# A change to a kernel

A Trainium2 kernel in Tile. Each change is traced through the code before it is run; then its result is given, and at the end why.

## The inputs

From the reference program:

~~~python
D_MODEL = 1024
BATCH = 1
SEQ = 1024
DEPTH = 2
GRID_W = 64
CTX_LEN = 256
HEAD_DIM = 64
A_HEADS = 8
A_KV_HEADS = 2
B_HEADS = 8
NB_KH_MAX = 8
NB_KW = 16
C_HEADS = 16
C_KV_HEADS = 2
C_WINDOW = 128
Q_BLOCK = 128
D_FF = 2816
CONV_W = 3
ROPE_THETA = 10000.0
LN_EPS = 1e-5
RMS_EPS = 1e-6
NEG = -1e30
DN_ALPHA = (2 * DEPTH) ** 0.25
DN_BETA = (8 * DEPTH) ** -0.25
N_EVEN = (DEPTH + 1) // 2
N_ODD = DEPTH // 2
A_Q = A_HEADS * HEAD_DIM
A_KV = A_KV_HEADS * HEAD_DIM
B_W = B_HEADS * HEAD_DIM
EVEN_IN = A_Q + 2 * A_KV + 3 * B_W
EVEN_MIX = A_Q + B_W
C_Q = C_HEADS * HEAD_DIM
C_KV = C_KV_HEADS * HEAD_DIM
ODD_IN = C_Q + 2 * C_KV
ODD_MIX = C_Q
kernel_name = 'hybrid_dit_gqa_natten_swa_convffn'
_drawn_inputs = setup_inputs
def setup_inputs(seed: int = 0) -> dict:
    key = jax.random.key(seed)
    ks = jax.random.split(key, 24)
    nrm = jax.random.normal
    f32 = jnp.float32
    return {
        'x': nrm(ks[0], (BATCH, SEQ, D_MODEL), f32),
        'c': nrm(ks[1], (BATCH, D_MODEL), f32),
        'ctx': nrm(ks[2], (BATCH, CTX_LEN, D_MODEL), f32),
        'c_ctx': nrm(ks[3], (D_MODEL,), f32),
        'ada_w': nrm(ks[4], (DEPTH, D_MODEL, 6 * D_MODEL), f32) * (0.5 * D_MODEL ** -0.5),
        'ada_b': nrm(ks[5], (DEPTH, 6 * D_MODEL), f32) * 0.02,
        'ln_g': 1.0 + 0.02 * nrm(ks[6], (DEPTH, 2, D_MODEL), f32),
        'ln_b': 0.02 * nrm(ks[7], (DEPTH, 2, D_MODEL), f32),
        'ev_w_in': nrm(ks[8], (N_EVEN, D_MODEL, EVEN_IN), f32) * D_MODEL ** -0.5,
        'ev_w_out': nrm(ks[9], (N_EVEN, EVEN_MIX, D_MODEL), f32) * (EVEN_MIX ** -0.5 * DN_BETA),
        'ev_q_gain': 1.0 + 0.02 * nrm(ks[10], (N_EVEN, HEAD_DIM), f32),
        'ev_k_gain': 1.0 + 0.02 * nrm(ks[11], (N_EVEN, HEAD_DIM), f32),
        'ev_rpb': 0.5 * nrm(ks[12], (N_EVEN, B_HEADS, 2 * NB_KH_MAX - 1, 2 * NB_KW - 1), f32),
        'od_w_in': nrm(ks[13], (N_ODD, D_MODEL, ODD_IN), f32) * D_MODEL ** -0.5,
        'od_w_out': nrm(ks[14], (N_ODD, ODD_MIX, D_MODEL), f32) * (ODD_MIX ** -0.5 * DN_BETA),
        'od_sink': nrm(ks[15], (N_ODD, C_HEADS), f32),
        'ffn_w_up': nrm(ks[16], (DEPTH, D_MODEL, 2 * D_FF), f32) * D_MODEL ** -0.5,
        'ffn_conv_w': nrm(ks[17], (DEPTH, CONV_W, 2 * D_FF), f32) * CONV_W ** -0.5,
        'ffn_conv_b': 0.02 * nrm(ks[18], (DEPTH, 2 * D_FF), f32),
        'ffn_w_down': nrm(ks[19], (DEPTH, D_FF, D_MODEL), f32) * (D_FF ** -0.5 * DN_BETA),
    }
def setup_inputs(seed=0):
    import zlib
    import numpy as np
    out = dict(_drawn_inputs(seed))
    spreads = {}
    factors = {'ctx': 5.948,
     'ada_b': 6.028,
     'ev_q_gain': 8.0,
     'ev_k_gain': 8.0,
     'ev_rpb': 42.631,
     'od_sink': 42.365,
     'ffn_conv_b': 8.0}
    for name, (base, spread) in spreads.items():
        noise = np.random.default_rng([zlib.crc32(name.encode()), seed]).standard_normal(out[name].shape)
        drawn = base * np.exp(spread * noise) if base else spread * noise
        out[name] = __import__('jax').numpy.asarray(drawn.astype(out[name].dtype))
    for name, factor in factors.items():
        out[name] = (out[name] * factor).astype(out[name].dtype)
    return out
~~~

## The kernel

This version passes the check below. Parts that the changes do not touch are left out, as marked.

~~~python
import math
from contextlib import ExitStack
import concourse.bass as bass
import concourse.tile as tile
from concourse import mybir
from concourse.masks import make_identity
from concourse._compat import with_exitstack
F = mybir.dt.float32
R = mybir.dt.float32r
AF = mybir.ActivationFunctionType
ALU = mybir.AluOpType
AX = mybir.AxisListType
PSUM = bass.MemoryType.PSUM
D = 1024
KT = 8
NLAT = 8
# ... lines 17 to 28 left out
def f32(ap):
    return ap.bitcast(F)
class Kern:
    def __init__(self, ctx, tc, io, upto=99, dbg=None):
        self.ctx, self.tc, self.nc, self.io = ctx, tc, tc.nc, io
        self.upto, self.dbg = upto, dbg or {}
        self.n = 0
# ... lines 36 to 38 left out
    def pool(self, name, bufs=1, side=None, space=None):
# ... lines 40 to 42 left out
        return self.tc.tile_pool(
            name=self.nm(name), bufs=bufs, side=side, reuse_waits="tile", **kw
        )
    def t(self, pool, shape, tag, dt=F, bufs=None):
        kw = {} if bufs is None else {"bufs": bufs}
        return pool.tile(shape, dt, tag=tag, name=self.nm(tag), **kw)
# ... lines 49 to 59 left out
        self.ident = self.t(cst, [128, 128], "ident")
# ... lines 61 to 74 left out
        for nm, sh in (
            ("qA", [4, 128, 2, TALL]), ("kA", [1, 128, 2, TALL]), ("vA", [TALL, 2, HD]),
            ("qB", [4, 128, 2, TALL]), ("kB", [4, 128, 2, TALL]), ("vB", [TALL, 8, HD]),
            ("yT0", [D, TALL]), ("x1", [TLAT, D]), ("x1c", [TCTX, D]),
            ("xnc", [TCTX, D]), ("x2", [TLAT, D]), ("ada", [2, 2, 6, D]), ("adp", [6, 128, D]),
            ("qC0", [4, 128, 2, TLAT]), ("qC1", [4, 128, 2, TLAT]), ("kC", [1, 128, 2, TALL]), ("vC", [TALL, 2, HD]),
# ... lines 81 to 110 left out
    def cols_late(self, tp, ppool, rows, tag, pool=None, bufs=1):
# ... lines 112 to 125 left out
    def cols(self, tp, ppool, rows, tag, pool=None, bufs=1):
# ... lines 127 to 181 left out
    def ada_items(self, tp, bank, jobs, W=256, nraw=1, nacc=2):
# ... lines 183 to 254 left out
        ps = bank()
# ... lines 256 to 278 left out
        ps = bank()
# ... lines 280 to 288 left out
        rows = [self.row128(lg), self.row128(lb)]
# ... lines 290 to 303 left out
    def stats(self, st, s6):
        nc = self.nc
        mv = self.t(st, [128, 2], "mv", bufs=3)
        nc.vector.bn_aggr(mv, s6.rearrange("p a b -> p (a b)"))
        rs = self.t(st, [128, 1], "rs", bufs=3)
        nc.gpsimd.tensor_scalar(rs, mv[:, 1:2], LN_EPS, 1.0, ALU.add, ALU.mult)
        nc.gpsimd.tensor_tensor(rs, rs, self.mhalf[:, :1], ALU.pow)
        return mv, rs
    def ln(self, st, z, s6, both):
        nc = self.nc
        mv, rs = self.stats(st, s6)
        n = 512 if both else D
        if both:
            nm = self.t(st, [128, 1], "nm")
# ... lines 318 to 322 left out
    def build_hT(self, st, pp, xn, ab, hi, lo, bufs=2, tags=("tr", "tr"), eng=None,
                 qs=(0, 1)):
        nc = self.nc
        for q in qs:
            ps = self.t(pp, [128, 512], tags[q]).rearrange("p (j t) -> p j t", j=4)
            for j in range(4):
                k = 4 * q + j
                nc.tensor.transpose(
                    ps[:, j, :], xn[:, k * 128 : (k + 1) * 128], self.ident
                )
            sg = self.t(st, [128, 4, 128], "hst", bufs=bufs)
            for j in range(4):
                k = 4 * q + j
                nc.scalar.activation(
                    sg[:, j, :], ps[:, j, :], AF.Identity,
                    bias=ab[:, 1, k : k + 1], scale=ab[:, 0, k : k + 1],
                )
            h, l, s = hi[:, 4 * q : 4 * q + 4], lo[:, 4 * q : 4 * q + 4], sg
            nc.vector.tensor_copy(h, s)
            (eng or nc.gpsimd).tensor_sub(l, s, f32(h))
    def mm3(self, ps, lh, ll, rh, rl, first, last):
        nc = self.nc
        nc.tensor.matmul(ps, lh, rh, start=first, stop=False)
        nc.tensor.matmul(ps, lh, rl, start=False, stop=False)
        nc.tensor.matmul(ps, ll, rh, start=False, stop=last)
    def prod_tok(self, pp, hT, t, ws, n):
        hi, lo, o = hT(t)
        ps = self.t(pp, [128, 512], "mm")
# ... lines 351 to 388 left out
    def hi_lo(self, st, ps, m, n, tag, scale=None):
# ... lines 390 to 399 left out
    def put_T(self, st, pp, src, nh, dst, t, scale=None):
        nc = self.nc
        m = nh // 2
        ps = self.t(pp, [128, 4, 128], "tr")
# ... lines 404 to 413 left out
    def l0_project(self):
# ... lines 415 to 417 left out
        H = [
# ... lines 419 to 423 left out
        xs = io["x"].rearrange("(r s c) d -> s r c d", r=16, s=8, c=8)
# ... lines 425 to 443 left out
        st = e1.enter_context(self.pool("st"))
# ... lines 445 to 452 left out
        def group(i, k):
# ... lines 454 to 459 left out
            nc.scalar.activation(
                sg[:, :n], ps[:, :n], AF.Identity,
                bias=m0[:, 0, k, v : v + 1], scale=m0[:, 1, k, v : v + 1],
            )
            hi = H[i][0][:, k].rearrange("p (j t) -> p j t", t=128)
            lo = H[i][1][:, k].rearrange("p (j t) -> p j t", t=128)
# ... lines 466 to 476 left out
        for nm, g in (("q", gq), ("k", gk)):
# ... lines 478 to 537 left out
        late = []
# ... lines 539 to 666 left out
    def smax1(self, sp, P, n, negm, nsink=None):
# ... lines 668 to 677 left out
    def pipeline(self, slices):
        fifo, late, pend = [], [], []
# ... lines 680 to 684 left out
        def take(pop, chunk, keep):
            flush(keep)
            n = 0
            while fifo and pop > 0:
# ... lines 689 to 691 left out
                w, first, last, bank = fifo.pop(0)
# ... lines 693 to 726 left out
    def pv4_banks(self, tp, pt, O, P, cols, vv, vts, dst, sp, queue):
        nc = self.nc
        m = len(cols)
        def bank(i):
# ... lines 731 to 739 left out
            def late():
                for a in range(2):
                    nc.tensor.matmul(
                        O[a * HD : (a + 1) * HD], vv[:, vts[i], :],
                        pT[:, a * 256 : (a + 1) * 256], start=(i == 0), stop=(i == m - 1),
                        skip_group_check=True,
                    )
                if i == m - 1:
                    y = self.t(sp, [128, 2, 128], "y", bufs=3)
                    nc.scalar.copy(y.rearrange("p a b -> p (a b)"), O)
                    queue.dma_start(dst, y)
            return late
        return [(1, i == 0, i == m - 1, lambda i=i: bank(i)) for i in range(m)]
    def pv2_banks(self, tp, pt, box, o, po, P, cols, v_of, vts, first, last, done):
        nc = self.nc
        m = len(cols)
        def bank(i):
# ... lines 757 to 767 left out
            def late():
                if i == 0 and first:
                    box["O"] = self.t(po, [128, 512], "pv")
                O = box["O"][:, o : o + 128]
                for x in range(n):
                    for a in range(2):
                        s = 2 * x + a
                        nc.tensor.matmul(
                            O[a * HD : (a + 1) * HD], v_of(a, vts[i + x]),
                            pT[:, s * 128 : (s + 1) * 128],
                            start=(i + x == 0), stop=(i + x == m - 1),
                            skip_group_check=True,
                        )
                if i + 2 >= m and last:
                    done()
# ... lines 783 to 789 left out
    def attn_ab(self):
        with ExitStack() as es:
            Pp = es.enter_context(self.pool("aP", bufs=8, side="right"))
            tp = es.enter_context(self.pool("aT", bufs=9, side="right"))
            sp = es.enter_context(self.pool("asm", bufs=2, side="right"))
# ... lines 795 to 800 left out
            sb, first, bias = self.slices_b(pools, es, eb)
# ... lines 802 to 808 left out
    def groups_a(self, pools):
        nc, d = self.nc, self.d
        Pp, tp, sp, ps, pt, po = pools
        kp, qp = self.ak, self.aq
        if True:
            kvs, qb = {}, {}
            def group(kv, t, first):
# ... lines 816 to 828 left out
                def ctx_part():
                    kk = kvs[kv][0]
                    qs = qb[kv, t - t % 2]
# ... lines 832 to 852 left out
                def lat_part(j):
                    kk = kvs[kv][0]
                    qs = qb[kv, t - t % 2]
# ... lines 856 to 898 left out
    def slices_b(self, pools, es, eb):
        nc, d, io = self.nc, self.d, self.io
        Pp, tp, sp, ps, pt, po = pools
# ... lines 902 to 935 left out
        def bias(j, a):
# ... lines 937 to 946 left out
        def unit(j, gs, box):
            kk, qs = hd[j]["k"], hd[j]["q"]
# ... lines 949 to 969 left out
            lo, hi = max(g - 1, 0), min(g + 2, NLAT)
# ... lines 971 to 988 left out
        def banks(j, gs, box):
# ... lines 990 to 1007 left out
            lo, hi = max(g - 1, 0), min(g + 2, NLAT)
# ... lines 1009 to 1083 left out
    def out_project(self, w_out, yT, order, xsrc, gate_of, finish, st, wx, pp,
# ... lines 1085 to 1100 left out
        for t in order:
# ... lines 1102 to 1120 left out
            s6 = self.t(st, [128, 2, 6], "s6", bufs=3)
# ... lines 1122 to 1146 left out
    def open_h2(self, name, n, side="right", off=0, pad=0):
# ... lines 1148 to 1150 left out
    def l0_out(self, h2l, h2c, pu):
        nc, io, d = self.nc, self.io, self.d
        with ExitStack() as es:
# ... lines 1154 to 1167 left out
            xs = io["x"].rearrange("(r s c) d -> s r c d", r=16, s=8, c=8)
# ... lines 1169 to 1173 left out
            def finish(t, xn):
                if t < NLAT:
                    self.build_B(st, pt, xn, self.m1[0], h2l, t, d["T0"], nc.gpsimd)
                    dst = xd[t]
                else:
                    o = slice((t - 8) * 128, (t - 7) * 128)
                    hi, lo = (v[:, :, o] for v in h2c)
                    self.build_hT(st, pt, xn, self.m1[1], hi, lo, bufs=3)
                    dst = d["x1c"][o, :]
                nc.gpsimd.dma_start(dst, xn)
            def first_up():
                W = self.early = {}
# ... lines 1186 to 1207 left out
    def ctx_up(self, pu, ws, h):
        T = h[0].shape[2]
        ps = self.t(pu, [128, 2, T], "u")
# ... lines 1211 to 1217 left out
    def ffn(self, pu0, h, xsrc, gate_row, norm, W, dT, finish):
        nc, io = self.nc, self.io
        T = h[0].shape[2]
        nt = T // 128
        NP = NF // 2
# ... lines 1223 to 1229 left out
        with ExitStack() as es, self.tc.manual_schedule(engines=every):
# ... lines 1231 to 1235 left out
            pd = es.enter_context(self.pool("fd", space=PSUM))
# ... lines 1237 to 1240 left out
            u, rows, raws, gts, wd, gb, make = W["u"], {}, {}, {}, {}, [], {}
            def row(f):
                rows[f] = self.t(raw, [128, D], "raw")
                nc.sync.dma_start(rows[f], dn[:, f, :])
# ... lines 1245 to 1261 left out
            for f in range(1, NP + 2):
# ... lines 1263 to 1283 left out
                new = []
# ... lines 1285 to 1333 left out
    def build_B(self, st, pp, xn, ab, B, t, dT, queue):
# ... lines 1335 to 1338 left out
        for q in range(2):
# ... lines 1340 to 1346 left out
            for j in range(4):
                k = 4 * q + j
                nc.scalar.activation(
                    s[:, j, :], ps[:, j, :], AF.Identity,
                    bias=ab[:, 1, k : k + 1], scale=ab[:, 0, k : k + 1],
# ... lines 1352 to 1368 left out
    def build_B1(self, st, pp, xn, ab, B, t, dT):
# ... lines 1370 to 1373 left out
        for q in range(2):
# ... lines 1375 to 1381 left out
            for j in range(4):
                k = 4 * q + j
                nc.scalar.activation(
                    s[:, j, :], ps[:, j, :], AF.Identity,
                    bias=ab[:, 1, k : k + 1], scale=ab[:, 0, k : k + 1],
# ... lines 1387 to 1430 left out
    def first_parts(self, l):
        def f():
            W = self.all_parts(self.up_raws(l, 0))
            self.early = (W, self.up_raws(l, 1))
# ... lines 1435 to 1443 left out
    def up_parts(self, raws):
# ... lines 1445 to 1448 left out
        def half(i, v):
# ... lines 1450 to 1481 left out
    def load_T(self, tp, stage, dT, m, off):
        nc = self.nc
        h, lo = (self.at(tp, (4, 512), f"T{m}{x}", o, o) for x, o in (("h", off), ("l", 0)))
        rs = [stage(c) for c in range(2)]
        n, J = dT.shape[2], dT.shape[4]
        part = [(0, 0, n // 2), (1, n // 2, n - 1), (1, n - 1, n)]
        def rows(c, a, b):
            if J == 128 and b == n:
                return self.tlast[m].unsqueeze(1)
            r = rs[c].rearrange("p a k j -> p (a k j)").rearrange(
                "p (t k j) -> p t k j", k=4, j=J
            )
            return r[:, a - c * n // 2 : b - c * n // 2]
# ... lines 1495 to 1503 left out
    def ffn2(self, l, B, hps, T, dT, xsrc, gate_row, view, begin, finish, norm, jobs=(),
# ... lines 1505 to 1507 left out
        NP = NF // 2
        E = mybir.EngineType
        every = {E.PE, E.Activation, E.DVE, E.Pool, E.SP}
        with ExitStack() as es:
# ... lines 1512 to 1552 left out
            def sides(cv, u, f):
                n = TLAT - 1
                for o, i, x in ((1, 0, 0), (0, 1, 2)):
                    nc.vector.scalar_tensor_tensor(
                        cv[:, o : o + n], u[:, i : i + n], cc[x][:, f : f + 1],
                        cv[:, o : o + n], ALU.mult, ALU.add,
                    )
            class conv:
                def __init__(s, ua, ug, p):
                    s.u, s.p = (ua, ug), p
# ... lines 1563 to 1575 left out
            class none:
# ... lines 1577 to 1579 left out
            if pre:
                W = early[0][0]
# ... lines 1582 to 1692 left out
        with ExitStack() as es, self.tc.manual_schedule(engines=every):
            zp = es.enter_context(self.pool("fz"))
            gp[0] = es.enter_context(self.pool("fgs", bufs=2 * last + 2 - len(share[1])))
            pd = es.enter_context(self.pool("fd", space=PSUM))
            z = [self.t(zp, [128, D], f"z{t}") for t in range(NLAT)]
            s6 = [self.t(zp, [128, 2, 6], f"s6{t}") for t in range(NLAT)]
            gate = self.t(zp, [128, D], "gate")
            def mm(i, t, ps):
                w, x = ga[i][t // 4], wd[i]
                c = slice((t % 4) * 128, (t % 4) * 128 + 128)
                self.mm3(ps, w[:, 0, c], w[:, 1, c], x[:, 0], x[:, 1],
                         i % NP == 0, i % NP == NP - 1)
            def add(n, t, tt):
                s = slice(n * 512, (n + 1) * 512)
                nc.vector.tensor_add(z[t][:, s], z[t][:, s], tt)
                nc.vector.bn_stats(s6[t][:, n], z[t][:, s])
            es2 = ExitStack()
            rp[:] = [es2.enter_context(self.pool("fr", bufs=6, side="right"))]
            with ExitStack() as e2:
                tp = e2.enter_context(self.pool("ft", side="right"))
                gb = [self.t(tp, [128, D], f"gb{x}") for x in range(2)]
                def rows(t):
                    nc.sync.dma_start(z[t], xsrc(t))
                def scale(t):
                    nc.vector.tensor_mul(z[t], z[t], gb[0])
                    nc.vector.tensor_add(z[t], z[t], gb[1])
                bank = [self.t(pd, [128, 512], f"d{t}") for t in range(NLAT)]
                side = self.ada_ahead(tp, jobs[10:], nc.gpsimd)
                tts = []
                for i in range(NP):
                    for j in range(4 if i == 0 else i + last, i + last + 1):
                        load(j)
                    if i == 1:
                        for x, row in zip(gb, norm):
                            self.bcast(x, row)
                        self.bcast(gate, gate_row)
                    if 2 <= i < 2 + NLAT:
                        rows(i - 2)
                    for t in range(NLAT):
                        mm(i, t, bank[t])
                        if i == NP - 1:
                            tts.append(self.t(tp, [128, 512], "tt", bufs=NLAT))
                            nc.vector.tensor_mul(tts[t], bank[t], gate[:, :512])
                    if i == 2:
                        for x in gb:
                            nc.vector.tensor_scalar(x, x, ALPHA, None, ALU.mult)
                    if 4 <= i < 4 + NLAT:
                        scale(i - 4)
                    if i:
                        next(side, None)
                bank = [self.t(pd, [128, 512], f"d{t}") for t in range(NLAT)]
                for i in range(NP, NP + 4):
                    load(i + last)
                    for t in range(NLAT):
                        mm(i, t, bank[t])
                    next(side, None)
                    for t in (2 * (i - NP), 2 * (i - NP) + 1):
                        add(0, t, tts[t])
                for _ in side:
                    pass
            for i in range(NP + 4, 2 * NP - last):
                load(i + last)
                for t in range(NLAT):
                    mm(i, t, bank[t])
# ... lines 1757 to 1782 stand in the diff
        HF = NF // 4
        def load(tag, i, n):
            r = self.t(tp, [128, 512], tag)
            nc.sync.dma_start(r, w[:, f + i * HF, n * 512 : (n + 1) * 512])
            return r
        def sub(o, x, y, i):
            nc.vector.tensor_sub(o, x, y)
            nc.gpsimd.dma_start(V[i * HF + f], o)
        for f in range(HF):
# ... lines 1792 to 1806 left out
    def ffn7(self, l, B, hps, T, dT, xsrc, gate_row, view, begin, finish, norm,
# ... lines 1808 to 1810 left out
        NP = NF // 2
# ... lines 1812 to 1814 left out
        with ExitStack() as es:
# ... lines 1816 to 1836 left out
            def raw():
                rp.append(rp.pop(0))
                return self.t(rp[0], [128, 2, 512], "raw")
            def load(j):
# ... lines 1841 to 1850 left out
                for i, w in enumerate(self.split([r[:, i] for i in range(m)], 512)):
                    wd[s + i] = w
                if j < 3:
                    for i, w in enumerate(self.split([g[:, i] for i in range(m)], 512)):
# ... lines 1855 to 1864 left out
            def centre(tag, u, f):
                cv = self.t(up, [128, TLAT], tag)
                nc.scalar.activation(
                    cv, u, AF.Identity, bias=cc[3][:, f : f + 1], scale=cc[1][:, f : f + 1]
                )
                return cv
            def sides(cv, u, f):
                n = TLAT - 1
                for o, i, x in ((1, 0, 0), (0, 1, 2)):
                    nc.vector.scalar_tensor_tensor(
                        cv[:, o : o + n], u[:, i : i + n], cc[x][:, f : f + 1],
                        cv[:, o : o + n], ALU.mult, ALU.add,
# ... lines 1877 to 1879 left out
            half = {}
            class conv:
                def __init__(s, ua, ug, i):
                    s.u, s.i, s.p = (ua, ug), i, ORDER[i]
# ... lines 1884 to 1893 left out
                def store(s):
                    f, x = s.i // 2, s.a
                    nc.vector.tensor_mul(x, x, s.g)
                    if s.i % 2 == 0:
                        half["k"] = x
# ... lines 1899 to 1902 left out
                    k = half["k"]
                    nc.vector.tensor_add(k[:, 512:], k[:, 512:], x[:, 512:])
                    put(0, f, k[:, 512:])
                def mix(s):
                    f, x, k = s.i // 2, s.a, half["k"]
# ... lines 1908 to 1915 left out
            class none:
# ... lines 1917 to 1919 left out
            if pre:
                W = early[0][0]
# ... lines 1922 to 2033 left out
        with ExitStack() as es, self.tc.manual_schedule(engines=every):
            zp = es.enter_context(self.pool("fz"))
            gp[0] = es.enter_context(self.pool("fgs", bufs=6))
            pd = es.enter_context(self.pool("fd", space=PSUM))
            z = [self.t(zp, [128, D], f"z{t}") for t in range(NLAT)]
            s6 = [self.t(zp, [128, 2, 6], f"s6{t}") for t in range(NLAT)]
# ... lines 2040 to 2044 left out
            gb = [self.t(gbp, [128, D], f"gb{x}") for x in range(2)]
            rp[:] = [fr]
            X, Y = ([self.t(pd, [128, 512], f"d{x}{t}") for t in range(4)] for x in "xy")
            banks = (Y, X, X, Y, Y, X, Y)
            NS = 7 * HF
            last = 9
            def mm(i, t):
                q, f = divmod(i, HF)
                c = slice(t * 128, t * 128 + 128)
                for k, (a, b) in enumerate(((0, 0), (0, 1), (1, 0))):
                    nc.tensor.matmul(
                        banks[q][t], ga[i][:, a, c], wd[i][:, b],
                        start=q < 2 and f + k == 0, stop=f == HF - 1 and k == 2,
                        skip_group_check=True,
                    )
            def evict(t, n, ps, v=None):
# ... lines 2061 to 2068 left out
                nc.vector.bn_stats(s6[t][:, n], z[t][:, s])
            def scale(t):
                nc.vector.tensor_mul(z[t], z[t], gb[0])
                nc.vector.tensor_add(z[t], z[t], gb[1])
            def end(t):
                finish(t, z[t], s6[t])[0]()
            jobs = {}
            def job(i, f, *a):
                jobs.setdefault(i, []).append(lambda: f(*a))
            def start():
                for x, row in zip(gb, norm):
                    self.bcast(x, row)
                self.bcast(gate, gate_row)
            def alpha():
                for x in gb:
                    nc.vector.tensor_scalar(x, x, ALPHA, None, ALU.mult)
# ... lines 2085 to 2088 left out
            for t in range(NLAT):
                job(8 + 3 * t, lambda t: nc.sync.dma_start(z[t], xsrc(t)), t)
                job((20 + 3 * t) if t < 4 else (46 + 2 * (t - 4)), scale, t)
            job(16, alpha)
            job(36, begin, es, pd)
# ... lines 2094 to 2103 left out
            for i in range(NS - last):
# ... lines 2105 to 2109 left out
                for t in range(4):
                    mm(i, t)
                for f in jobs.pop(i, ()):
                    f()
            assert not jobs and 2 * ahead > NS
            for t in range(4):
                for i in range(NS - last, NS):
                    mm(i, t)
                evict(4 + t, 0, Y[t])
                end(4 + t)
    def scale_rows(self, x, dr, g, b):
        nc = self.nc
        nc.vector.tensor_mul(x, x, g)
        nc.vector.tensor_add(x, x, b)
        nc.gpsimd.dma_start(dr, x)
    def l1_project(self, H, abc, wkv, kv):
        nc, io, d = self.nc, self.io, self.d
        with ExitStack() as es:
# ... lines 2128 to 2136 left out
            nc.vector.tensor_scalar(snk, snk, -1.0, None, ALU.mult)
# ... lines 2138 to 2141 left out
            def hT(t):
                if t < NLAT:
                    return H["l"][0], H["l"][1], t * 128
                return H["c"][0], H["c"][1], (t - 8) * 128
            gb, xs = {}, {}
            def load_rows(t):
                if t == 0:
                    for n in ("ln_g", "ln_b"):
                        gb[n] = self.t(st, [128, 512], n)
                        self.bcast(gb[n], io[n][0, 1, :512])
                if t < NLAT:
                    x = self.t(self.raw, [128, D], "raw")[:, :512]
                    xs[t] = x, d["x2"][t * 128 : (t + 1) * 128, :512]
                    nc.sync.dma_start(*xs[t])
            def ev_kv(t, ps):
                self.put_v(st, ps[:, 128:256], 2, d["vC"][t * 128 : (t + 1) * 128])
                k = self.t(st, [128, 512], "q", bufs=3)
                r = H["r"] if t < 2 else rp
                if t < NLAT:
                    self.rope(st, ps, 2, r[:, t, 0:HD], r[:, t, HD:], k[:, :128])
                else:
                    nc.scalar.copy(k[:, :128], ps[:, :128])
                return lambda: self.put_T(st, pt, k, 2, d["kC"], t)
            def ev_q(h0):
                def ev(t, ps):
# ... lines 2167 to 2171 left out
                    if h0:
                        load_rows(t + 1)
                        self.scale_rows(*xs.pop(t), gb["ln_g"], gb["ln_b"])
# ... lines 2175 to 2186 left out
                yield
                for _ in self.ada_sum(
                    st, lambda: self.t(pa, [128, 512], "small"), acc, 1, 0, part, o, 512
                ):
                    yield
            def products(t, ws, n, evac):
                hi, lo, o = hT(t)
                ps = self.t(pp, [128, 512], "mm")
                for k in range(KT):
                    self.mm3(
                        ps[:, :n], hi[:, k, o : o + 128], lo[:, k, o : o + 128],
                        ws[k][0][:, :n], ws[k][1][:, :n], k == 0, k == KT - 1,
                    )
                late.append(evac(t, ps))
                if len(late) > 2:
                    late.pop(0)()
            def rows_c(t):
                xc = self.t(self.raw, [128, D], "raw")
                nc.sync.dma_start(xc, d["xnc"][t * 128 : (t + 1) * 128, :])
                s6 = self.t(st, [128, 2, 6], "s6c")
                for i in range(2):
                    nc.vector.bn_stats(s6[:, i, :], xc[:, i * 512 : (i + 1) * 512])
                mv, rs = self.stats(st, s6)
                nm = self.t(st, [128, 1], "nmc")
                nc.vector.tensor_scalar(nm, mv[:, 0:1], rs, -1.0, ALU.mult, ALU.mult)
                nc.scalar.activation(xc, xc, AF.Identity, bias=nm, scale=rs)
                return xc
            def turn_c(t, xc):
                hi, lo = (v[:, :, t * 128 : (t + 1) * 128] for v in H["c"])
                self.build_hT(st, pt, xc, abc, hi, lo, bufs=2, eng=nc.vector)
            late, xc, sums = [], {}, {}
            warm = self.t(st, [128, 1], "warm")
            def sum_load(t):
                if t < NLAT:
                    sums[t] = sum_rows(t)
# ... lines 2222 to 2233 stand in the diff
                    sum_load(t + 1)
                    if t in (2, 3):
                        xc[t - 2] = rows_c(t - 2)
                    products(t, wq, 512, ev_q(0))
                    if t in (3, 4):
                        turn_c(t - 3, xc[t - 3])
                    next(sums[t])
                    for _ in sums.pop(t - 1, ()):
                        pass
                    if t == 5:
                        for c in (8, 9):
                            products(c, wkv, 256, ev_kv)
                        wq2 = self.load_in(w, 512, 512, nc.vector, range(4))
                wq2 += self.load_in(w, 512, 512, nc.vector, range(4, KT))
                self.ckv = {0: self.load_kvC(self.ck, 0)}
                load_rows(0)
                for t in range(NLAT):
                    products(t, wq2, 512, ev_q(512))
                    if t == 0:
                        for _ in sums.pop(NLAT - 1):
                            pass
                    if t == 3:
                        self.cqb = {(0, 0, 0): self.load_qC(self.cq, 0, 0, 0)}
                        a = d["ada"]
                        self.m3 = self.mod_cols(
                            st, pa, io["ln_g"][1, 0], io["ln_b"][1, 0],
# ... lines 2260 to 2263 left out
                self.q_last = late.pop()
                for f in late:
                    f()
    def load_kvC(self, kp, kv):
        d = self.d
        return (
            self.load_k(kp, d["kC"][0, kv * HD : (kv + 1) * HD]),
            self.load_v(kp, d["vC"][:, kv]),
        )
    def load_qC(self, qp, kv, t, b):
        return self.load_q(
            qp, self.d[f"qC{kv}"][2 * b : 2 * b + 2, :, :, t * 128 : t * 128 + 256]
        )
    def attn_c(self):
        nc, d, io = self.nc, self.d, self.io
        self.mix = (4, 10)
        with self.eC as es:
# ... lines 2281 to 2284 left out
            sp = es.enter_context(self.pool("csm", bufs=2, side="right"))
# ... lines 2286 to 2288 left out
            def row():
                return self.t(Pp, [128, 641], "P")[:, :512]
            def turn_last():
                ps = self.t(pt, [128, 512], "T").rearrange("p (j t) -> p j t", j=4)
                for j in range(4):
                    nc.tensor.transpose(
                        ps[:, j], self.q_last[:, j * 128 : (j + 1) * 128], self.ident
                    )
                dv = d["qC1"].rearrange("j p l t -> l p j t")
                for l, v in enumerate(self.hi_lo(self.ring, ps, 4, 128, "w", HD ** -0.5)):
                    nc.sync.dma_start(dv[l][:, :, TLAT - 128 :], v)
            xs, gb = {}, []
            def x_load(t):
                if t == 0:
# ... lines 2303 to 2310 stand in the diff
                    io["w_out1"], i // 2, i % 2, row()
# ... lines 2312 to 2321 stand in the diff
            def group(kv, t, b):
                lo, hi = max(t - 1, 0), min(t + 2, NLAT)
                o = 640 if t == 0 else 0
                n = 256 + (hi - lo) * 128
                h0 = kv * 8 + b * 4
                ts = slice(t * 128, (t + 1) * 128)
                box = {}
                def load():
                    if t == 0 and b == 0 and kv not in kvs:
                        kvs[kv] = self.load_kvC(kp, kv)
                    if t % 2 == 0 and (kv, t, b) not in qb:
                        qb[kv, t, b] = self.load_qC(qp, kv, t, b)
                def scores():
# ... lines 2335 to 2337 left out
                    def unit(j):
                        def f():
                            if j == 0:
                                negm[0] = self.t(sp, [128, 4], "nm", bufs=3)
                            kk, vv = kvs[kv]
                            qs = qb[kv, t - t % 2, b]
                            s = [self.t(ps, [128, 1024], "S") for _ in range(2)]
                            for c, k in (
                                (slice(256, 512), slice(TLAT, TALL)),
                                (slice(512, 256 + n), slice(lo * 128, hi * 128)),
                            ):
                                self.qk_pair(
                                    [x[:, c] for x in s], qs[:, j], kk, qt, k
                                )
                            for a in range(2):
                                h = 2 * j + a
                                p = self.t(Pp, [128, 641], "P")
                                nc.vector.tensor_tensor_reduce(
                                    p[:, :n], s[a][:, 256 : 256 + n], msk[:, o : o + n], -1.0,
                                    snk[:, h0 + h : h0 + h + 1], ALU.add, ALU.min,
                                    negm[0][:, h : h + 1],
                                )
                                P.append(p)
                                self.smax1(
                                    sp, p, n, negm[0][:, h : h + 1], snk[:, h0 + h : h0 + h + 1]
                                )
# ... lines 2364 to 2367 left out
                def values():
                    return self.pv4_banks(
                        tp, pt, O[:, t % 2 * 256 : t % 2 * 256 + 256], box["P"], [128 * i for i in range(n // 128)], kvs[kv][1],
                        [8, 9] + list(range(lo, hi)),
                        d["yT1"][h0 * 64 : h0 * 64 + 256, ts].rearrange(
                            "(a p) t -> p a t", p=128
                        ), sp, nc.scalar if t >= 6 else nc.sync,
                    )
                return load, scores
            with self.manual_pe():
                self.pipeline(self.slices([
                    group(kv, t + i, b) for t in range(0, NLAT, 2)
                    for kv in range(2) for b in range(2) for i in range(2)
                ], side))
    def l1_out(self, h2l, px):
        nc, io, d = self.nc, self.io, self.d
        with ExitStack() as es:
# ... lines 2385 to 2393 left out
            def rows(name):
                return lambda t: d[name][t * 128 : (t + 1) * 128, :]
            def finish(t, xn):
                self.build_B1(st, pt, xn, ab, h2l, t, d["T1"])
                nc.gpsimd.dma_start(rows("x3")(t), xn)
# ... lines 2399 to 2416 left out
            self.out_project(
                io["w_out1"], d["yT1"], list(range(8)),
                rows("x2"), lambda t: gate, finish, st, wx, pp,
                after=first_x, last=rest, mid=weights,
            )
    def run(self):
# ... lines 2423 to 2429 left out
        def rows(name):
            return lambda t: d[name][t * 128 : (t + 1) * 128, :]
# ... lines 2432 to 2439 left out
        box, H, HP = {}, {}, []
        def finish_c(st, z):
            for t in range(2):
                nc.gpsimd.dma_start(rows("xnc")(t), z[t])
        norm = (io["ln_g"][0, 0], io["ln_b"][0, 0])
        hT, T = self.ffn(pu0, h2c, rows("x1c"), a[0, 1, 5], norm, self.early, d["T0"], finish_c)
        hps = [hl, hT]
        hc.__exit__(None, None, None)
        pu.__exit__(None, None, None)
        def begin_l(es, pd):
            p, H["l"] = self.open_h2("h1l", TLAT)
            HP.append(p)
            HP.append(self.pool("rp0", side="right"))
            H["r"] = self.t(HP[-1].__enter__(), [128, 2, 128], "rp")
# ... lines 2454 to 2473 stand in the diff
            if i == 0:
                for k in (0, 4):
                    wraw.append(self.t(self.raw, [128, 4, 256], "raw"))
                    nc.sync.dma_start(wraw[-1], wv[:, k : k + 4, 1024:1280])
            for r in (wraw[0][:, :2], wraw[0][:, 2:]) if i == 0 else (wraw[1][:, 2 * i - 2 : 2 * i],):
                (w2,) = self.split([r], 512)
                v = w2.rearrange("p l (k n) -> p l k n", n=256)
                wkv.extend((v[:, 0, k], v[:, 1, k]) for k in range(2))
# ... lines 2482 to 2488 stand in the diff
                         *wkv[k], k == 0, k == KT - 1)
            nc.scalar.copy(kv[t], ps[:, :256])
        def view0(u, h):
            return u.rearrange("p (h r s c) -> p h s r c", h=2, r=8, s=8)[:, h]
        def view1(u, h):
            return u[:, h * 512 : (h + 1) * 512]
        self.ffn2(0, h2l, hps, T, d["T0"], rows("x1"), a[0, 0, 5], view0, begin_l, finish_l, norm,
                  jobs=[(1, p, 0, o) for p in (2, 3, 4, 5) for o in range(0, D, 256)], early=self.early, ahead=ahead, fill=fill)
        p, H["c"] = self.open_h2("h1c", TCTX)
        HP.append(p)
# ... lines 2499 to 2502 left out
        self.l1_project(H, self.m2[1], wkv, kv)
# ... lines 2504 to 2515 left out
        def begin_o(es, pd):
# ... lines 2517 to 2521 left out
        def finish_o(t, z, s6):
            st = box["st"]
            mv, rs = self.stats(st, s6)
            def norm_t():
                nc.vector.scalar_tensor_tensor(
                    z, z, mv[:, 0:1], box["g"], ALU.subtract, ALU.mult
                )
                nc.vector.scalar_tensor_tensor(z, z, rs, box["b"], ALU.mult, ALU.add)
                q = nc.gpsimd if t < 4 else nc.sync
                q.dma_start(io["out"][t * 128 : (t + 1) * 128, :], z)
            return norm_t, None
        self.ffn7(1, h2l, [hl, pxc], {}, d["T1"], rows("x3"), a[1, 0, 5], view1, begin_o, finish_o,
# ... lines 2534 to 2559 left out
def _constants():
# ... lines 2561 to 2575 left out
    rs = np.clip(r - 4, 0, 8)
    row = (r[None, :] >= rs[:, None]) & (r[None, :] < rs[:, None] + 8)
    mb = [row] * 3
    for s in range(3):
        dx = (8 * (s - 1) + c)[None, :] - c[:, None]
        mb.append((dx >= -8) & (dx <= 7))
# ... lines 2582 to 2604 left out
def kernel(**inputs):
# ... lines 2606 to 2620 left out
    io["out"] = nc.dram_tensor("out_0_dram", (1024, 1024), F, kind="ExternalOutput").ap()
# ... lines 2622 to 2625 left out
~~~

## The check

Each version is built for the chip and then run in the instruction-level simulator with its race detector on. The run must end, and the outputs must be finite and agree with the reference within bounds. A version can fail by a data race, a semaphore race, a deadlock, NaN or inf, wrong values, a read of memory that it has not written, or a refusal by the build. The simulator fills memory that was never written with NaN and refuses most reads of bytes that still belong to an earlier tile. Tile gives a tile its slot at its first write; tiles of one tag take their slots in the order in which the code first writes them, while other ready work may be reordered; a deadlock over slots is found when the kernel is built. The race detector takes semaphore waits and drains, with what follows from them, as order. Queue order serves between TensorE's matmuls and transposes, except in the row-tile case below; on another engine it does not order a compute instruction's write after an earlier compute instruction's read, whatever the distance. It also counts as data races, when nothing orders them, two engines on one PSUM bank and 32-partition quadrant, reads included; two matmuls from different row tiles of one tiling mode into one bank and quadrant; and two Pool instructions in which different Q7 cores both read or both write the same 16 partitions, the cores being counted from each operand's start partition. A wait on an engine's compute instruction covers its earlier compute instructions. Most reads of SBUF or PSUM bytes last written under another tensor's name are refused, padding included.

## Change 1, to the kernel above

~~~diff
--- before.py
+++ after.py
@@ -1757,26 +1757,40 @@
             es2.close()
             begin(es, pd)
             tp2 = es.enter_context(self.pool("ft2", bufs=2))
-            late = []
             ahead(0)
+            F = [None] * NLAT
+            half = 2 * NP - last + last // 2
             for t in range(NLAT):
                 if t in (4, 6):
                     ahead(t // 2 - 1)
-                for i in range(2 * NP - last, 2 * NP):
+                for i in range(2 * NP - last, half):
+                    mm(i, t, bank[t])
+                if t > 1:
+                    F[t - 2].turn(t - 2)
+                if t > 0:
+                    F[t - 1].scale()
+                if t > 1:
+                    F[t - 2].cast(0)
+                for i in range(half, 2 * NP):
                     mm(i, t, bank[t])
                 tt = self.t(tp2, [128, 512], "tt")
                 nc.vector.tensor_mul(tt, bank[t], gate[:, 512:])
                 add(1, t, tt)
-                norm_t, new = finish(t, z[t], s6[t])
-                old = late.pop(0) if len(late) > 1 else lambda q: None
-                old(0)
-                norm_t()
-                old(1)
-                late.append(new)
-            for i, f in enumerate(late):
-                fill(i, self.t(pd, [128, 512], f"d{i}"))
-                f(0)
-                f(1)
+                F[t] = finish(t, z[t], s6[t])
+                if t > 1:
+                    F[t - 2].cast(1)
+            def d(i):
+                return self.t(pd, [128, 512], f"d{i}")
+            fill(0, d(0))
+            F[6].turn(2)
+            F[7].scale()
+            F[6].cast(0)
+            F[6].cast(1)
+            fill(1, d(1))
+            fill(2, d(4))
+            F[7].turn(5)
+            F[7].cast(0)
+            F[7].cast(1)
     def mix_down(self, tp, l):
         nc, V = self.nc, self.d["V"]
         w = self.io["down"][l].rearrange("(f p) n -> p f n", p=128)
@@ -2222,12 +2236,11 @@
                     next(sums[t])
             E = mybir.EngineType
             with self.tc.manual_schedule(engines={E.PE, E.DVE}):
-                for t in range(NLAT):
-                    if t < 2:
-                        late.append(ev_kv(t, kv[t]))
-                    else:
-                        products(t, wkv, 256, ev_kv)
-                    if t == 1:
+                for t in range(3):
+                    late.append(ev_kv(t, kv[t]))
+                for t in range(3, NLAT):
+                    products(t, wkv, 256, ev_kv)
+                    if t == 3:
                         wq = self.load_in(w, 0, 512, nc.vector)
                 sum_load(0)
                 for t in range(NLAT):
@@ -2303,8 +2316,9 @@
                     for n in ("ln_g", "ln_b"):
                         gb.append(self.t(sp, [128, 512], n, bufs=1))
                         self.bcast(gb[-1], io[n][0, 1, 512:])
-                xs[t] = self.t(sp, [128, 512], "xs"), d["x2"][t * 128 : (t + 1) * 128, 512:]
+                xs[t] = row(), d["x2"][t * 128 : (t + 1) * 128, 512:]
                 nc.sync.dma_start(*xs[t])
+                self.scale_rows(*xs[t], *gb)
             side = {1: turn_last, 4: lambda: self.out_rows(io["w_out1"], 2)}
             for i in range(4):
                 side[12 + 3 * i] = lambda i=i: self.out_weight(
@@ -2312,10 +2326,9 @@
                 )
             def out_first():
                 self.out_y(d["yT1"], 0, [row(), row()])
-            for t in range(NLAT):
-                side[5 + 3 * t] = lambda t=t: x_load(t)
-                side[7 + 3 * t] = lambda t=t: self.scale_rows(*xs.pop(t), *gb)
-            side[27] = out_first
+            for t, g in enumerate((6, 8, 10, 14, 17, 20, 23, 25)):
+                side[g] = lambda t=t: x_load(t)
+            side[28] = out_first
             msk, snk = self.msnk
             kvs, qb = self.ckv, self.cqb
             O = self.t(po, [128, 512], "pv")
@@ -2454,20 +2467,41 @@
             nc.sync.dma_start(H["r"], io["rope1"][:, :2])
             box["st"] = es.enter_context(self.pool("finl"))
             box["pd"] = pd
-        def finish_l(t, z, s6):
-            mv, rs = self.stats(box["st"], s6)
-            def norm_t():
-                nm = self.t(box["st"], [128, 1], "nmr", bufs=3)
-                nc.vector.tensor_scalar(nm, mv[:, 0:1], rs, -1.0, ALU.mult, ALU.mult)
-                nc.scalar.activation(z, z, AF.Identity, bias=nm, scale=rs)
-            def late(q):
-                hi, lo = (v[:, :, t * 128 : (t + 1) * 128] for v in H["l"])
-                b = min(t, NLAT - 2) + q
-                self.build_hT(box["st"], box["pd"], z, self.m2[0], hi, lo,
-                              tags=(f"d{b}",) * 2, eng=nc.vector, qs=(q,))
+        kern = self
+        class finish_l:
+            def __init__(s, t, z, s6):
+                s.t, s.z = t, z
+                s.mv, s.rs = kern.stats(box["st"], s6)
+            def scale(s):
+                nm = kern.t(box["st"], [128, 1], "nmr", bufs=3)
+                nc.vector.tensor_scalar(nm, s.mv[:, 0:1], s.rs, -1.0, ALU.mult, ALU.mult)
+                nc.scalar.activation(s.z, s.z, AF.Identity, bias=nm, scale=s.rs)
+            def turn(s, b):
+                s.h = []
+                for q in range(2):
+                    ps = kern.t(box["pd"], [128, 512], f"d{b + q}")
+                    ps = ps.rearrange("p (k t) -> p k t", k=4)
+                    s.h.append(kern.t(box["st"], [128, 4, 128], "hst", bufs=2))
+                    for j in range(4):
+                        k = 4 * q + j
+                        nc.tensor.transpose(
+                            ps[:, j], s.z[:, k * 128 : (k + 1) * 128], kern.ident
+                        )
+                    for j in range(4):
+                        k = 4 * q + j
+                        nc.scalar.activation(
+                            s.h[q][:, j], ps[:, j], AF.Identity,
+                            bias=kern.m2[0][:, 1, k : k + 1],
+                            scale=kern.m2[0][:, 0, k : k + 1],
+                        )
+            def cast(s, q):
+                hi, lo = (
+                    v[:, 4 * q : 4 * q + 4, s.t * 128 : (s.t + 1) * 128] for v in H["l"]
+                )
+                nc.vector.tensor_copy(hi, s.h[q])
+                nc.vector.tensor_sub(lo, s.h[q], f32(hi))
                 if q == 1:
-                    nc.sync.dma_start(rows("x2")(t), z)
-            return norm_t, late
+                    nc.sync.dma_start(rows("x2")(s.t), s.z)
         wraw, wkv, kv = [], [], []
         def ahead(i):
             wv = io["w_in1"].rearrange("(k p) n -> p k n", p=128)
@@ -2482,7 +2516,7 @@
         def fill(t, ps):
             if t == 0:
                 sb = self.t(self.ring, [128, 2, 512], "w")
-                kv.extend(sb[:, i, :256] for i in range(2))
+                kv.extend(sb[:, i, o : o + 256] for o in (0, 256) for i in range(2))
             (hi, lo), o = H["l"], t * 128
             for k in range(KT):
                 self.mm3(ps[:, :256], hi[:, k, o : o + 128], lo[:, k, o : o + 128],
~~~

### Trace

1. The diff, hunk by hunk.
 - `ffn2` tail: the `late` list is replaced by `F[t]` objects with `turn`/`scale`/`cast`. The matmuls of each bank are split at `half`. It touches PSUM tags d0..d7, `hst`, `nmr`, `mv`, `rs`, and `fill` is called for 0, 1, 2 on d0, d1, d4.
 - `l1_project`: `ev_kv` is called for t = 0, 1, 2 from `kv`, products start at t = 3, and `wq` is loaded at t == 3. It touches the list `late` and tag `q` (bufs=3).
 - `attn_c` `x_load`: `xs` moves from `sp` to `row()` (tag P), and `scale_rows` is called at once.
 - `attn_c` side keys: x_load goes to 6, 8, 10, 14, 17, 20, 23, 25, and out_first to 28.
 - `run`: `finish_l` becomes a class.
 - `fill`: `kv` gets four slices of one `w` tile.

2. PSUM tags in the tail. At trip t, `turn(t - 2)` takes d{t-2} and d{t-1}. At t=2 these are d0 and d1: bank[0] and bank[1] were last read by the `tensor_mul` of trips 0 and 1. At t=5 they are d3 and d4: d3 was last used by trip 4's turn (d2, d3), and d4 is bank[4], read at trip 4. At t=7 they are d5 and d6, with bank[6] read at trip 6. After the loop come d0, then d2/d3, d1, d4 and d5/d6, all with earlier readers finished in code order. Could a PE instruction wait for something issued behind it? Each release hangs on a DVE or ACT instruction of an earlier point, so no cycle is formed.

3. `hst` has two slots. `turn` writes h0 and h1. `cast(0)` and `cast(1)` of the previous object are both issued before that, at the middle and end of trip t-1. After the loop, F[6]'s casts precede `F[7].turn(5)`. This closes.

4. Is z scaled before it is transposed? `F[t - 1].scale()` runs at trip t and `turn` at trip t+1. F[6] is scaled at trip 7 and turned afterwards. F[7] is scaled before `F[7].turn(5)`. `mv`/`rs` (bufs=3) have at most two live pairs. `nm` is [128,1] on DVE, used as the bias of an ACT activation, which is legal. The x2 store reads z after the scale. Clean.

5. `F = [None] * NLAT` shadows the dtype name inside `ffn2`. The default `dt=F` of `t` was bound at class level, and `f32` reads the module name. Printed lines of `ffn2` use no other `F`; lines 1512 to 1552 and 1582 to 1692 are left out.

6. `fill`: wkv needs eight entries. `ahead(0)` splits two pieces (4 entries), and `ahead(1)` and `ahead(2)` add 2 each, at t=4 and t=6, giving 8. `H["l"]` columns 0..383 come from the casts of F[0], F[1] and F[2], before `fill`. kv = [sb0[:256], sb1[:256], sb0[256:], sb1[256:]], so kv[0..2] are disjoint 256-wide slices, each written by `nc.scalar.copy(kv[t], ps[:, :256])` and read by `ev_kv`. kv[3] is never read.

7. `late` in `l1_project`. Before, two appends left length 2; `products` appended to 3, popped one, and stayed at 2. Now three direct appends leave length 3. `products(3)` appends to 4, and `if len(late) > 2: late.pop(0)()` pops only one, so the length is 3. The pop is an `if`, not a loop, so the length stays at 3 for the whole phase.

8. Does the extra pending entry lock tag `q`, bufs=3? k0, k1 and k2 hold all slots when `ev_kv(3)` writes k3. The only reader that must finish is the transpose of k0, issued next on PE behind the matmuls of t=3. That transpose does not need k3. The write waits for PE, and that transpose waits only for earlier work, so the write is merely delayed. The `tr` tile's reader on DVE comes after k3's write only in the code, and PE has already passed k0's transpose by then. No cycle is visible; the middle of `ev_q` is left out.

9. Does anything read a result of a deferred `put_T` too early? `ev_kv` returns `lambda: self.put_T(st, pt, k, 2, d["kC"], t)`, the only printed writer of kC. The order of products at the end of the first q loop is q5, c=8, c=9 (both in the `t == 5` branch), q6, q7. With steady length 3:
 - after c=9: [q5, 8, 9]
 - after q6: [8, 9, q6]
 - after q7: [9, q6, q7]
 With the old length 2 the last state was [q6, q7], and `put_T` for 9 had already run.

10. The next statements are `wq2 += ...` and `self.ckv = {0: self.load_kvC(self.ck, 0)}`. `load_kvC` loads `d["kC"][0, kv * HD : (kv + 1) * HD]`, which is [64, 2, TALL] with TALL = 1280 columns, context included. Token block 9 is columns 1152..1279. Its writer is still inside `late` and is called only by the pop in `products(0, wq2, ...)`, after the load. The dependency tracker sees a read followed by a write, so it makes the write wait for the read; it cannot turn that around.

11. Could those columns have another writer? kC is its own tensor (`kA` and `kB` are separate). Context blocks reach it only through `products(c, wkv, 256, ev_kv)` for c = 8, 9. Could the load skip them? The scores use `slice(TLAT, TALL)` of `kk`, and `kvs` is `self.ckv`, whose entry 0 is not reloaded because of `kv not in kvs`. So the columns are taken from this load and used. vC is unaffected, because `put_v` runs at once inside `ev_kv`.

12. The end of the phase: `self.q_last = late.pop()` still takes the last entry, and `for f in late` runs the two others. The qC0 load at t == 3 reads blocks 0 and 1, popped long before.

13. `attn_c`: the side keys 1, 4, 6, 8, 10, 12, 14, 15, 17, 18, 20, 21, 23, 25 and 28 are distinct and below 32. `gb` is filled at t=0 before `scale_rows`. The P slot of `xs` has only the load, two DVE operations and the store as accessors, so it is released without later code. No fault found.

14. Weighing. The tail's banks close through earlier evictions. The one fault found is certain on every schedule: kC columns 1152..1279 are read from DRAM by `load_kvC` before any instruction writes them. The tracker orders that pair, so it is not a race. Since the simulator fills such memory with NaN, the failure could also be reported as NaN, but its first event is the read of unwritten memory. The forecast is a refusal at that read.

Verdict before the run: it reads memory that it has not written, or goes out of bounds (chance of passing: 4 in 100).

### Result

The version produced NaN or inf.

~~~text
NonfiniteError: kC_25_93 has 16384 nan elements, 10%
~~~

## Trying a fix

Steps 7, 9 and 10 found it: `kC_25_93` is kC, and `load_kvC` reads 64 · 2 · 1280 = 163840 elements, of which block 9's 64 · 2 · 128 = 16384 are the 10% NaN. One pop after the three direct appends restores length two.

~~~diff
--- before.py
+++ after.py
@@ -2239,4 +2239,5 @@
                 for t in range(3):
                     late.append(ev_kv(t, kv[t]))
+                late.pop(0)()
                 for t in range(3, NLAT):
                     products(t, wkv, 256, ev_kv)
~~~

`late` holds two entries before `products(3)`, so after q7 it is [q6, q7] and block 9 of kC is written before the load. Three `q` tiles are pending at most, as in the passing kernel, and `kv` has been read before the early `put_T`. PE waits there only for earlier evictions. The remaining risk is a second fault in the tail or in `attn_c`, which the NaN stop may have hidden. Chance of passing: 88 in 100.

The patched version passed the check.

The pass bears out that the third entry in `late` held block 9's `put_T` past the load. A drain of that entry at any point before the load would remove the same fault. The tail and `attn_c` hunks were never tested alone, and the patched version was not run on a chip. The patch cures the fault. It gives up block 0's `put_T` behind the matmuls of `products(3)`. "PE waits there only for earlier evictions" is false: those transposes also wait for `ev_kv(0)` to write `k`. A `while` in `products` should also serve, since it would bring the list back to two entries in `products(3)`; it was not run.

## Why change 1 failed

The deciding rule comes from the code and the check's text: a deferred store must be issued before the load that needs it, and unwritten memory holds NaN. Before the change a list length of two protected the load, since `products` for q7 popped 9. A chip would be harmed (not run): the load would take whatever DRAM held, and `slice(TLAT, TALL)` feeds it to the context scores.

The trace in hindsight. The cause was right. Steps 9 and 10 decided it, with step 7 supplying the length of three.

Step 14 misjudged how the fault would surface: "The forecast is a refusal at that read". The run reported NaN instead, an outcome the same step had named as possible. Its "The tracker orders that pair" is an inference that neither the message nor the pass of the patched version shows or denies.

Recounted and sound: block 9 is columns 1152 to 1279, wkv reaches eight entries, and the list after q7 is [9, q6, q7].

The first result settles step 8's doubt about a slot cycle on tag `q`, because that version built and ran as far as a NaN. Step 5 rested on left-out lines of `ffn2`, and step 8 on the left-out middle of `ev_q`. The patched version passed with the tail and `attn_c` hunks in place, which agrees with steps 2 to 4 and 13.

To carry over. When a change alters how a deferred-work list is filled or drained, recount its length and list which stores are still pending at each later load of the same DRAM tensor. A list drained one per call by an `if` keeps any extra entry until something else removes it.
